# A change to a kernel

A Trainium2 kernel in raw Bass. Each change is traced through the code before it is run; then its result is given, and at the end why.

## The inputs

From the reference program:

~~~python
D_MODEL = 1024
BATCH = 1
SEQ = 1024
DEPTH = 1
GLA_HEADS = 4
GLA_DK = 64
GLA_DV = 128
GLA_RANK = 16
GLA_GATE_TEMP = 16.0
GLA_CHUNK = 64
GLA_WIDTH = GLA_HEADS * GLA_DV
DIFF_HEADS = 4
DIFF_DH = 64
DIFF_DV = 2 * DIFF_DH
DIFF_WIDTH = DIFF_HEADS * DIFF_DV
Q_BLOCK = 128
MIX_WIDTH = GLA_WIDTH + DIFF_WIDTH
REL_BUCKETS = 32
REL_MAX_DIST = 128
D_FF = 2816
CONV_WIDTH = 3
N_MOD = 6
EPS = 1e-6
IN_SIZES = (
    GLA_HEADS * GLA_DK,
    GLA_HEADS * GLA_DK,
    GLA_WIDTH,
    GLA_WIDTH,
    GLA_RANK,
    GLA_RANK,
    DIFF_HEADS * 2 * DIFF_DH,
    DIFF_HEADS * 2 * DIFF_DH,
    DIFF_WIDTH,
)
IN_TOTAL = sum(IN_SIZES)
_first_inputs = first_inputs
_narrow_inputs = first_inputs
DEPTH_2 = 2
GRID_W = 64
CTX_LEN = 256
MIX_WIDTH_2 = D_MODEL
S5_WIDTH = (3 * MIX_WIDTH_2) // 4
FNET_WIDTH = MIX_WIDTH_2 - S5_WIDTH
S5_H = 16
S5_GROUPS = S5_WIDTH // S5_H
S5_P = 64
FNET_GROUPS = 4
FNET_GW = FNET_WIDTH // FNET_GROUPS
POOL_WIDTH = MIX_WIDTH_2 // 2
CONV_K = 3
def setup_inputs(seed=0):
    out = dict(first_inputs(seed))
    for name, value in second_inputs(seed + 1).items():
        if name != "x":
            out[name + "_2"] = value
    return out
def setup_inputs(seed=0):
    import zlib
    import numpy as np
    out = dict(_drawn_inputs(seed))
    spreads = {}
    factors = {'diff_lambda_q1': 30.656,
     'diff_lambda_q2': 8.0,
     'ctx_2': 64.0,
     'c_ctx_2': 64.0,
     'norm_g_2': 8.0,
     'ada_b_2': 3.869,
     's5_lam_re_2': 64.0,
     's5_lam_im_2': 37.728,
     's5_log_step_2': 58.92,
     's5_b_re_2': 49.072,
     's5_b_im_2': 43.24,
     's5_c_re_2': 53.624,
     's5_c_im_2': 50.536,
     's5_d_2': 7.824,
     's5_glu_w_2': 2.905,
     's5_glu_b_2': 42.532,
     'pool_scale_2': 41.186,
     'final_g_2': 8.005}
    for name, (base, spread) in spreads.items():
        noise = np.random.default_rng([zlib.crc32(name.encode()), seed]).standard_normal(out[name].shape)
        drawn = base * np.exp(spread * noise) if base else spread * noise
        out[name] = __import__('jax').numpy.asarray(drawn.astype(out[name].dtype))
    for name, factor in factors.items():
        out[name] = (out[name] * factor).astype(out[name].dtype)
    return out
~~~

## The kernel

This version passes the check below. Parts that the changes do not touch are left out, as marked.

~~~python
import numpy as np
import concourse.bass as bass
from concourse import mybir
from contextlib import ExitStack
F32 = mybir.dt.float32
F32R = mybir.dt.float32r
ACT = mybir.ActivationFunctionType
ALU = mybir.AluOpType
P = 128
D = 1024
L = 1024
KD = D // P
# ... lines 13 to 27 left out
S5W = 768
K5 = S5W // P
GROUPS = 48
SH = 16
SP_ = 64
CT = 8
NC5 = LS // CT
NCTX = LC // CT
NLAT = L // CT
GB = 6
# ... lines 38 to 63 left out
def in_pairs(engine, n, body, after_first=lambda: None):
# ... lines 65 to 85 left out
        self.hi = [ctx.enter_context(nc.sbuf_tensor(f"w_hi{s}", [P, D], F32R)) for s in range(2)]
        self.lo = [ctx.enter_context(nc.sbuf_tensor(f"w_lo{s}", [P, D], F32R)) for s in range(2)]
        self.loaded = [ctx.enter_context(nc.semaphore(f"w_loaded{s}")) for s in range(2)]
# ... lines 89 to 98 left out
def project(nc, st, name, weights, n, kb, rhs_hi, rhs_lo, tokens, evacuator, evacuate, store=None, before=(), beside=None, stats=None,
            after=None, ahead=(), tail=None, late=False, early=0, vector_low=False, warm=0, open_gate=None):
# ... lines 101 to 116 left out
            def load(i):
                if i >= 2:
                    sp.wait_ge(st.split, base + i - 1)
                sp.dma_start(st.staged[i % 2][:, 0:widths[i]], units[i]).then_inc(st.loaded[i % 2], 16)
# ... lines 121 to 308 left out
    st.ready = len(ahead)
    st.late = late
    st.loads = [loads[0] + 16 * ((n + 1) // 2), loads[1] + 16 * (n // 2)]
# ... lines 312 to 318 left out
        self.nc, self.st, self.n, self.inputs, self.places = nc, st, n, inputs, places
# ... lines 320 to 410 left out
class PairInputs:
    KH = KD // 2
    def __init__(self, nc, g, ctx, name, norm, t1, t2, t3, hi, lo, strips_done):
        self.nc, self.norm, self.t1, self.t2, self.t3 = nc, norm, t1, t2, t3
        self.hi, self.lo, self.strips_done = hi, lo, strips_done
        self.t4 = (hi[:, 0:self.KH, BANK:L], lo[:, 0:self.KH, BANK:L])
        self.rise = ctx.enter_context(nc.sbuf_tensor(f"{name}_rise", [P, self.KH], F32))
        self.formed = ctx.enter_context(nc.semaphore(f"{name}_formed"))
        self.high_ready = ctx.enter_context(nc.semaphore(f"{name}_high"))
        self.low_ready = ctx.enter_context(nc.semaphore(f"{name}_low"))
    def products(self):
        hi, lo, half = self.hi, self.lo, self.KH
# ... lines 423 to 425 left out
        v, half, of = self.nc.vector, self.KH, self.norm.scaled_half
# ... lines 427 to 437 left out
        half, of = self.KH, self.norm.scaled_half
# ... lines 439 to 446 left out
        to = (self.t2, self.t1, self.t3, self.t4)[which]
        of = self.norm.scaled_half(0, self.KH) if which == 3 else to[2]
        self.nc.scalar.copy(to[0], of).then_inc(self.high_ready, 1)
    def low_of(self, dve, which):
        to, at = {2: (self.t2, 1), 3: (self.t3, 3), 1: (self.t1, 2), 4: (self.t4, 4)}[which]
# ... lines 452 to 455 left out
        of = self.norm.scaled_half(0, self.KH) if which == 4 else to[2]
# ... lines 457 to 460 left out
def odd_mixer(nc, g, st, x, rhs_hi, rhs_lo, y, work, before, inputs, ahead, open_gate, spilled):
    S = 4
# ... lines 463 to 466 left out
    n, N = len(ALONE), len(PAIRS)
# ... lines 468 to 476 left out
    taps = lambda k, j: g.vecs[:, VEC["conv_w2"] + 4 * k + j:VEC["conv_w2"] + 4 * k + j + 1]
    halves = (slice(0, BANK), slice(BANK, L))
    with ExitStack() as ctx:
# ... lines 480 to 482 left out
        loaded = ctx.enter_context(nc.semaphore("pool_loaded"))
# ... lines 484 to 511 left out
        def _(sp):
            def load(i):
                sp.dma_start(st.staged[i % 2][:, :], units[i]).then_inc(st.loaded[i % 2], 16)
# ... lines 515 to 802 left out
    st.ready = len(ahead)
    st.late = True
    st.taken += S
    st.loads = [loads[0] + 16 * (n // 2 + N), loads[1] + 16 * (n // 2 + N)]
class Store:
    def __init__(self, nc, ctx, name, tokens, to, back=None, left_open=None):
        self.places = [ctx.enter_context(nc.sbuf_tensor(f"{name}_place{s}", [P, tokens], F32)) for s in range(2)]
        self.stored = [(left_open or ctx).enter_context(nc.semaphore(f"{name}_stored{s}")) for s in range(2)]
        self.to, self.back, self.left_open = to, back, left_open is not None
class Norms:
    def __init__(self, nc, ctx):
# ... lines 814 to 864 left out
class InverseRms(Part):
    def __init__(self, nc, g, nm, ctx, name, x, kb, tokens, rstd=None, psum=None, squares=None, acc=None, cols=None, halved=False):
        self.nc, self.g, self.nm, self.x, self.kb = nc, g, nm, x, kb
        self.tiles = tokens // P
        self.sq = squares
        if squares is None:
            self.sq = [ctx.enter_context(nc.sbuf_tensor(f"sq_{name}{s}", [P, tokens], F32))[:, :] for s in range(2)]
        self.acc = acc
        if acc is None:
            self.acc = ctx.enter_context(nc.sbuf_tensor(f"acc_{name}", [P, tokens], F32))[:, :]
        self.rstd, self.in_sbuf, self.placed0 = rstd, rstd is not None, nm.n_placed
        nm.n_placed += self.in_sbuf
        if cols is None:
            cols = ctx.enter_context(nc.sbuf_tensor(f"rms_cols_{name}", [P, whole_lines(tokens // P)], F32))[:, 0:tokens // P]
        self.cols = cols
        if psum is None:
            psum = ctx.enter_context(nc.psum_tensor(f"ps_{name}", [P, -(-tokens // BANK) * BANK], F32))
# ... lines 882 to 908 left out
        nc, nm = self.nc, self.nm
# ... lines 910 to 964 left out
class HalvedRms:
    HALVES = (slice(0, BANK), slice(BANK, L))
    TILES = BANK // P
    def __init__(self, nc, g, nm, ctx, name, x, psum, squares, acc, residual_psum, evacuate):
        self.nc, self.g, self.nm, self.x, self.ps, self.sq, self.acc = nc, g, nm, x, psum, squares, acc
        self.last_ps, self.evacuate = residual_psum, evacuate
        self.cols = ctx.enter_context(nc.sbuf_tensor(f"rms_cols_{name}", [P, whole_lines(TT)], F32))[:, 0:TT]
        self.strips0, self.added0, self.n0 = nm.n_strips, nm.n_added, nm.n_halved
        nm.n_strips += KD - 1
        nm.n_added += KD - 1
        nm.n_halved += 1
# ... lines 976 to 983 left out
        nc, nm = self.nc, self.nm
# ... lines 985 to 1034 left out
class SplitHalves(Part):
    def __init__(self, nc, g, nm, st, ctx, name, x, weight, scale, shift, hi, lo, rms, t):
        self.nc, self.g, self.nm, self.st, self.x, self.t, self.rms = nc, g, nm, st, x, t, rms
        self.gain = ctx.enter_context(nc.sbuf_tensor(f"gain_{name}", [P, whole_lines(KD)], F32))[:, 0:KD]
        self.weight, self.scale, self.shift, self.hi, self.lo = weight, scale, shift, hi, lo
        self.split0, self.gain0, self.scaled0 = nm.n_split, nm.n_gains, nm.n_scaled
        nm.n_split += 2 * KD
        nm.n_gains += 1
        nm.n_scaled += 2 * KD
        self.strips, self.taken, self.loaded = st.strips, st.taken, st.loads[1]
# ... lines 1045 to 1066 left out
        nc, nm, st = self.nc, self.nm, self.st
# ... lines 1068 to 1086 left out
        st = self.st
# ... lines 1088 to 1099 left out
        st, nc = self.st, self.nc
# ... lines 1101 to 1121 left out
class SplitHalvesKept(SplitHalves):
    def __init__(self, nc, g, nm, st, ctx, name, x, weight, scale, shift, hi, lo, rms, kept):
        super().__init__(nc, g, nm, st, ctx, name, x, weight, scale, shift, hi, lo, rms, None)
        self.kept = kept.rearrange("p a (b t) -> p (a b) t", t=BANK)
# ... lines 1126 to 1131 left out
class ScaleSplit(Part):
    def __init__(self, nc, g, nm, ctx, name, x, kb, weight, scale, shift, hi, lo, rstd, t, halved=False):
        self.nc, self.g, self.nm, self.x, self.kb, self.t, self.rstd = nc, g, nm, x, kb, t, rstd
        self.gain = ctx.enter_context(nc.sbuf_tensor(f"gain_{name}", [P, whole_lines(kb)], F32))[:, 0:kb]
        self.weight, self.scale, self.shift, self.hi, self.lo = weight, scale, shift, hi, lo
        self.split0, self.gain0, self.scaled0 = nm.n_split, nm.n_gains, nm.n_scaled
        self.half0, self.halved = nm.n_half_split, halved
        self.half_scaled0 = nm.n_half_scaled
        nm.n_half_scaled += halved
        nm.n_half_split += halved
        nm.n_split += kb
        nm.n_gains += 1
        nm.n_scaled += kb
# ... lines 1145 to 1148 left out
        nc, nm, t = self.nc, self.nm, self.t
# ... lines 1150 to 1180 left out
class RunningRms(InverseRms):
    def __init__(self, nc, g, nm, ctx, name, x, kb, tokens, psum, squares, cols=None):
        super().__init__(nc, g, nm, ctx, name, x, kb, tokens, None, psum, squares, squares[0], cols)
        self.warm = True
        nm.n_strips, nm.n_added = self.strips0, self.added0
        self.squared = ctx.enter_context(nc.semaphore(f"squared_{name}"))
        self.counted = ctx.enter_context(nc.semaphore(f"counted_{name}"))
# ... lines 1188 to 1197 left out
class NormaliseSplit(Part):
    def __init__(self, nc, g, nm, ctx, name, x, kb, weight, scale, shift, hi, lo, rms, t, summed=False, inverted=False, also=None):
        self.nm, self.rms, self.summed, self.inverted, self.also = nm, rms, summed, inverted, also
        self.split = ScaleSplit(nc, g, nm, ctx, name, x, kb, weight, scale, shift, hi, lo, rms.rstd, t, rms.halved)
        self.kb, self.split0, self.half0 = kb, self.split.split0, self.split.half0
# ... lines 1203 to 1227 left out
class SplitParts(Part):
    def __init__(self, nc, nm, x, kb, hi, lo, halved=False, open_gate=None):
        self.open_gate = open_gate
        self.nc, self.nm, self.x, self.kb, self.hi, self.lo = nc, nm, x, kb, hi, lo
        self.split0, self.half0, self.halved = nm.n_split, nm.n_half_split, halved
        nm.n_half_split += halved
        nm.n_split += kb
# ... lines 1235 to 1261 left out
class OpenGate:
    def __init__(self, nc, st, ctx, name, k, ps, function, bias, out, other):
        self.nc, self.st, self.k, self.ps, self.function, self.bias, self.out, self.other = nc, st, k, ps, function, bias, out, other
        self.activated = ctx.enter_context(nc.semaphore(f"{name}_gate_activated"))
        self.multiplied = ctx.enter_context(nc.semaphore(f"{name}_gate_multiplied"))
        self.strips = None
# ... lines 1268 to 1275 left out
class OpenPair:
    def __init__(self, nc, ctx, name, k, z, out):
        self.nc, self.k, self.out, self.both = nc, k, out, z
        self.z = (z[:, 0, :], z[:, 1, :])
        self.activated = ctx.enter_context(nc.semaphore(f"{name}_gates_activated"))
        self.multiplied = ctx.enter_context(nc.semaphore(f"{name}_gates_multiplied"))
# ... lines 1282 to 1286 left out
class LoadStrips(Part):
    def __init__(self, x, dram, loaded, scalar_reads=False, behind=None):
        self.behind = behind
        self.x, self.dram, self.loaded, self.scalar_reads = x, dram, loaded, scalar_reads
# ... lines 1291 to 1330 left out
class S5Parameters:
# ... lines 1332 to 1336 left out
    def __init__(self, nc, g, f, ctx, par):
        def tile(name, cols, dt=F32):
            return ctx.enter_context(nc.sbuf_tensor(name, [P, cols], dt))[:, :]
# ... lines 1340 to 1346 left out
        self.loaded = ctx.enter_context(nc.semaphore("s5_par_in_loaded"))
# ... lines 1348 to 1364 left out
        for to, name in ((self.b_in, "s5_b"), (self.par[:, 2 * GROUPS * SH:4 * GROUPS * SH], "s5_c")):
# ... lines 1366 to 1494 left out
        to, x, y, op = (("bb_re", b_re, b_im, ALU.subtract), ("bb_im", b_im, b_re, ALU.add))[half]
# ... lines 1496 to 1501 left out
def front(nc, g, st, nm, lam, x_in, mixed, cond):
    PIECES = 4
    HALF = KD // 2 * BANK
    with ExitStack() as ctx:
# ... lines 1506 to 1516 left out
        row = [ctx.enter_context(nc.sbuf_tensor(f"ada_row{s}", [P, BANK], F32)) for s in range(PIECES)]
# ... lines 1518 to 1612 left out
def projections(nc, g, st, x_in, qk, fwd, mixed, kst_tok, decay, norm, hi, lo, cond, image_stored):
# ... lines 1614 to 1620 left out
    PIECES = 8
# ... lines 1622 to 1634 left out
    with ExitStack() as ctx:
# ... lines 1636 to 1649 left out
        stored = g.early("v_stored")
# ... lines 1651 to 1896 left out
    st.ready = 0
    st.loads = [loads[0] + 16 * ((n + 1) // 2), loads[1] + 16 * (n // 2)]
def gla_mixer(nc, g, mixed, kd, vtok, qk, fwd, kst_tok, decay, states):
# ... lines 1900 to 1903 left out
    with ExitStack() as ctx:
# ... lines 1905 to 1938 left out
        def gated_qk(d, s, h):
            row, by_dir = slice(DK * h, DK * h + DK), qk if d else fwd
# ... lines 1941 to 1944 left out
        def _(sp):
            def back(to, at, n, loaded):
# ... lines 1947 to 1980 left out
        def _(pe):
            def update(u):
# ... lines 1983 to 1985 left out
                for n in range(HALF * half, HALF * half + HALF):
                    tile, row, at = n // 2, CHUNK * (n % 2), (n // 2 % 4) * P
# ... lines 1988 to 2002 left out
            def outputs(n):
# ... lines 2004 to 2014 left out
                for d in range(2):
                    for c in range(2):
                        for h in range(2):
                            row, tok = slice(DK * h, DK * h + DK), t * P + c * CHUNK
# ... lines 2019 to 2107 left out
class BiasLine:
    def __init__(self, nc, g, ctx, onehot, line):
        self.nc, self.g, self.onehot, self.line = nc, g, onehot, line
        self.table = ctx.enter_context(nc.sbuf_tensor("rel_table", [BUCKETS, HEADS], F32))
        self.loaded = g.early("bias_loaded")
        self.looked_up = g.early("bias_looked_up")
        self.copied = g.early("bias_copied")
        self.stored = g.early("bias_line_stored")
    def load(self, act):
        act.dma_start(self.table[:, :], self.g.dram["rel_table"]).then_inc(self.loaded, 16)
        act.dma_start(self.onehot, self.g.dram["onehot"]).then_inc(self.loaded, 16)
# ... lines 2119 to 2134 left out
def diff_lambda(nc, g, lam, ctx):
# ... lines 2136 to 2138 left out
    loaded = g.early("lambda_loaded")
    by_dve = g.early("lambda_by_dve")
    by_act = g.early("lambda_by_act")
    def load(act):
        act.dma_start(rows[:, :, :].rearrange("p a d -> p (a d)"), g.dram["lambda"].to_broadcast([P, 4 * DK])).then_inc(loaded, 16)
# ... lines 2144 to 2158 left out
class Positions(Part):
    def __init__(self, nc, g, ctx, room):
        self.nc, self.g = nc, g
        self.row, self.part, self.step = room[:, 0, :].bitcast(mybir.dt.int32), room[:, 1, :].bitcast(mybir.dt.int32), room[:, 2:4, :]
        self.loaded = g.early("pos_loaded")
        self.by_dve = g.early("pos_by_dve")
# ... lines 2165 to 2185 left out
def general_bias(nc, g, image_stored):
# ... lines 2187 to 2189 left out
    with ExitStack() as ctx:
        def tile(name, shape, dt=F32):
            return ctx.enter_context(nc.sbuf_tensor(name, shape, dt))
# ... lines 2193 to 2198 left out
        loaded = g.early("general_loaded")
        prepared = g.early("general_prepared")
        by_dve = g.early("general_by_dve")
        stored = g.early("general_stored")
# ... lines 2203 to 2255 left out
def diff_attention(nc, g, st, mixed, kd, vtok, lam, image_stored):
    N = HEADS * TT
    base, loads = st.strips, tuple(st.loads)
    with ExitStack() as ctx:
        def tile(name, shape):
            return ctx.enter_context(nc.sbuf_tensor(name, shape, F32))
# ... lines 2262 to 2321 left out
        def _(pe):
            def scores(n):
                h = n // TT
                pe.wait_ge(q_ready, n + 1)
                for half in range(2):
                    if n:
                        pe.wait_ge(biased, 2 * n - 1 + half)
                    for i in range(2):
                        row, piece = slice(DK * i, DK * i + DK), half ^ (i * n % 2)
# ... lines 2331 to 2474 left out
    st.ready = 2
class ChunksBack:
    def __init__(self, nc, g, ctx, u, norm, spilled, most, last):
        self.nc, self.g, self.u, self.norm, self.spilled, self.most, self.last = nc, g, u, norm, spilled, most, last
    def load(self, sp, i):
        if i == 0:
            sp.wait_ge(self.spilled, 16)
            sp.wait_ge(self.norm.nm.scaled, self.norm.split.scaled0 + KD)
        n = P // SH
        rows = self.g.dram["u"][i * P:(i + 1) * P, :, :]
        for j in range(CT):
            sp.dma_start(self.u[j * SH:(j + 1) * SH, i * n:(i + 1) * n, :], rows[:, j, :].rearrange("(g h) c -> h g c", h=SH)).then_inc(self.most if i < K5 - 1 else self.last, 16)
# ... lines 2487 to 2493 left out
    def wait_last(self, pe):
        pe.wait_ge(self.last, 16 * CT)
class StepMatrices:
    N = GROUPS // MB
    OPS = 12
    def __init__(self, nc, g, ctx, room, par):
        def tile(name, shape):
            return ctx.enter_context(nc.sbuf_tensor(name, shape, F32))
        self.nc, self.g = nc, g
        self.of = par_views(par)
        self.bp = tile("s5_bp", [P, 2, MB, CT, SH])
        self.cp = room[:, 0:2 * MB * SLOTS * SH].rearrange("p (c i e h) -> p c i e h", c=2, i=MB, h=SH)
        self.bt, self.taps = tile("s5_bt", [P, 2, MB, P]), tile("s5_taps", [SH, MB, 2 * CT - 1, SH])
# ... lines 2507 to 2528 left out
    def store_lags(self, sp, b, lags):
        groups = slice((b % 2) * MB, (b % 2 + 1) * MB)
        for j in lags:
            sp.dma_start(self.g.dram["toeplitz"][b // 2, j * SH:(j + 1) * SH, groups, :],
                         self.taps[:, :, CT - 1 - j:2 * CT - 1 - j, :].rearrange("p i e h -> p i (e h)")).then_inc(self.taps_stored, 16)
    def all_stored(self, sp):
        sp.wait_ge(self.cp_stored, 16 * self.N)
        sp.wait_ge(self.bt_stored, 16 * self.N)
        sp.wait_ge(self.taps_stored, 16 * CT * self.N)
# ... lines 2538 to 2541 left out
    def product(self, pool, b, out, at, x, y, op, steps):
        v, (xa, ya), (xb, yb) = self.nc.gpsimd, x, y
# ... lines 2544 to 2548 left out
        v.tensor_tensor(out, wide(xa), stretched(ya), ALU.mult).then_inc(self.by_pool, 1)
# ... lines 2550 to 2580 left out
    def tap(self, pe, b, ps):
        for i in range(MB):
            for c, name in enumerate(("bb_re", "bb_im")):
                for d, a in ((0, 0), (1, SLOTS - CT)):
                    row = slice(SP_ * d, SP_ * d + SP_)
# ... lines 2586 to 2589 left out
    def take_taps(self, dve, b, ps):
# ... lines 2591 to 2593 left out
        if b:
            dve.wait_ge(self.taps_stored, 16 * CT * b)
# ... lines 2596 to 2600 left out
        v.tensor_tensor(here, kt[0][:, :, 0:SH], self.skip[:, b * MB:(b + 1) * MB, :], ALU.add).then_inc(self.taken, 1)
        dve.wait_ge(self.taken, 2 * b + 1)
        v.tensor_tensor(here, here, kt[1][:, :, P - SH:P], ALU.add).then_inc(self.taken, 1)
class SecondAda:
    FIRST = 12
    PIECES = 12
# ... lines 2607 to 2609 left out
    def __init__(self, nc, g, ctx, cond, w):
        self.nc, self.g, self.cond = nc, g, cond
        self.w = w
        self.acc = [ctx.enter_context(nc.sbuf_tensor(f"ada2_acc{s}", [P, 2, BANK], F32)) for s in range(2)]
        self.loaded = [ctx.enter_context(nc.semaphore(f"ada2_loaded{s}")) for s in range(2)]
        self.weighted = ctx.enter_context(nc.semaphore("ada2_weighted"))
        self.summed = ctx.enter_context(nc.semaphore("ada2_summed"))
        self.modulated = ctx.enter_context(nc.semaphore("ada2_modulated"))
# ... lines 2618 to 2623 left out
    def load(self, sp, q):
        if q >= 2:
            sp.wait_ge(self.weighted, self.ops(q - 1))
        sp.dma_start(self.w[q % 2], self.g.dram["w_ada"][self.FIRST + q // 4, :, (q % 4) * self.WIDE:(q % 4 + 1) * self.WIDE]
                     ).then_inc(self.loaded[q % 2], 16)
# ... lines 2629 to 2661 left out
class SplitAhead:
# ... lines 2663 to 2666 left out
    def __init__(self, nc, g, ctx, room, mats):
        self.nc, self.g, self.mats = nc, g, mats
        self.room, self.hi = room[0:2], [r.bitcast(F32R) for r in room[2:4]]
        self.loaded = [g.middle(f"fz_ahead_loaded{s}") for s in range(2)]
        self.high = g.middle("fz_ahead_high")
        self.low = g.middle("fz_ahead_low")
        self.stored = [g.middle(f"fz_ahead_stored{s}") for s in range(2)]
    def sync(self, sp, i):
        if i in self.STORE:
            q = self.STORE[i]
            sp.wait_ge(self.low, q + 1)
            sp.dma_start(self.g.dram["fz_lo"][q], self.room[q % 2]).then_inc(self.stored[q % 2], 16)
        for q in self.LOAD.get(i, ()):
# ... lines 2680 to 2682 left out
            if q >= 2:
                sp.wait_ge(self.stored[q % 2], 16 * (q // 2))
            sp.dma_start(self.room[q % 2], self.g.dram["w_fz"][q + 2]).then_inc(self.loaded[q % 2], 16)
# ... lines 2686 to 2694 left out
    def all_stored(self, engine):
        for s in range(2):
            engine.wait_ge(self.stored[s], 16 * (KD // 2))
def gated_ffn(nc, g, st, x, hi, lo, ps_dn, before, t_gate, t_val, a_hi, a_lo, mats, ada, ahead, ps_up, context, into, early):
# ... lines 2699 to 2714 left out
    with ExitStack() as ctx:
# ... lines 2716 to 2906 left out
        def _(dve):
# ... lines 2908 to 2924 left out
            def taps(j, which, t):
# ... lines 2926 to 2966 left out
    st.ready = len(ahead)
    st.loads = [loads[0] + 16 * (n // 2), loads[1] + 16 * (n // 2)]
class IntoBlockTwo:
    BY_POOL = KD // 2
    def __init__(self, nc, g, ctx, x, first, second, sq, spilled):
        self.nc, self.g, self.x, self.first, self.second, self.sq, self.spilled = nc, g, x, first, second, sq, spilled
        self.scaled = ctx.enter_context(nc.semaphore("x2_scaled"))
        self.by_pool = ctx.enter_context(nc.semaphore("x2_coded_by_pool"))
        self.by_dve = ctx.enter_context(nc.semaphore("x2_coded_by_dve"))
        self.row = sq[0][0:1, :]
        self.in_row = ctx.enter_context(nc.semaphore("x2_in_row"))
        self.row_by_act = ctx.enter_context(nc.semaphore("x2_row_by_act"))
        self.row_by_dve = ctx.enter_context(nc.semaphore("x2_row_by_dve"))
        self.squared = ctx.enter_context(nc.semaphore("x2_squared"))
# ... lines 2981 to 2991 left out
    def vector(self, dve):
# ... lines 2993 to 3002 left out
        self.nc.vector.tensor_copy(self.row[:, BANK:L], self.second.ps[0:1, BANK:L]).then_inc(self.row_by_dve, 1)
# ... lines 3004 to 3009 left out
    def squares(self, act):
# ... lines 3011 to 3014 left out
        self.nc.scalar.copy(self.row[:, 0:BANK], self.second.ps[0:1, 0:BANK]).then_inc(self.row_by_act, 1)
# ... lines 3016 to 3034 left out
class ContextNorm:
    SUMS, APPLY = KF - 3, KF - 2
    def __init__(self, nc, g, ctx, xc, room, weight, scale, shift):
        self.nc, self.g, self.xc, self.weight, self.scale, self.shift = nc, g, xc, weight, scale, shift
        self.sq = [r.rearrange("p c n -> p (c n)").rearrange("p (k t) -> p k t", t=LC) for r in room]
        self.cols = ctx.enter_context(nc.sbuf_tensor("context_cols", [P, LC // P], F32))
        self.gain = ctx.enter_context(nc.sbuf_tensor("context_gain", [P, KD], F32))
        self.loaded = ctx.enter_context(nc.semaphore("context_loaded"))
        self.squared = ctx.enter_context(nc.semaphore("context_squared"))
        self.added = ctx.enter_context(nc.semaphore("context_added"))
        self.summed = ctx.enter_context(nc.semaphore("context_summed"))
        self.inverted = ctx.enter_context(nc.semaphore("context_inverted"))
# ... lines 3047 to 3049 left out
    def load(self, sp):
        sp.dma_start(self.xc, self.g.dram["ctx"].rearrange("(k p) t -> p k t", p=P)).then_inc(self.loaded, 16)
# ... lines 3052 to 3069 left out
    def mean(self, dve, ps):
        dve.wait_ge(self.summed, 1)
        self.nc.vector.tensor_scalar(self.cols[:, :], ps[:, 0:LC // P], 1.0 / D, EPS, ALU.mult, ALU.add).then_inc(self.inverted, 1)
# ... lines 3073 to 3092 left out
class SplitContext(Part):
    def __init__(self, nc, ctx, xc, hi, lo):
        self.nc, self.xc, self.hi, self.lo = nc, xc, hi, lo
        self.high = ctx.enter_context(nc.semaphore("context_high"))
        self.low = ctx.enter_context(nc.semaphore("context_low"))
# ... lines 3098 to 3107 left out
    def wait(self, pe, i):
        pe.wait_ge(self.low, i + 1)
def bt_rooms(lo, hi):
    return [r[:, MB * k:MB * k + MB, 0:LC] for r in (lo, hi) for k in range(2)]
# ... lines 3112 to 3118 stand in the diff
    base, loads, taken = st.strips, tuple(st.loads), st.taken
    rhs_hi, rhs_lo = hi[:, :, LC:LS], lo[:, :, LC:LS]
    u_f, free_hi, free_lo = over_hi[:, :, 0:LC], over_hi[:, :, LC:LS], over_lo[:, :, LC:LS]
    low = over_lo[:, :, 0:LC]
    first_room, room = bt_rooms(lo[:, :, 0:LC].bitcast(F32), hi[:, :, 0:LC].bitcast(F32)), bt_rooms(over_lo, over_hi)
# ... lines 3124 to 3159 left out
    with ExitStack() as ctx:
        t1 = ctx.enter_context(nc.sbuf_tensor("s5_t1", [P, 2, GROUPS], F32))
        t2 = ctx.enter_context(nc.sbuf_tensor("s5_t2", [P, 2, GROUPS], F32))
# ... lines 3163 to 3178 left out
        by_act = ctx.enter_context(nc.semaphore("fnet_by_act"))
        folded = ctx.enter_context(nc.semaphore("fnet_folded"))
        y_stored = ctx.enter_context(nc.semaphore("fnet_stored"))
        loaded = [ctx.enter_context(nc.semaphore(f"s5_out_loaded{s}")) for s in range(ROOMS)]
# ... lines 3183 to 3189 stand in the diff
        FNET_IN = 2 + HT
        FNET_OUT = FNET_IN + 1
        block = ctx.enter_context(nc.Block())
        @block.sync
        def _(sp):
            def weights(i, s):
                sp.dma_start(st.staged[s][:, :], g.dram["w_fz"][i]).then_inc(st.loaded[s], 16)
            back.load_last(sp)
            for b in range(slots, UP):
                sp.wait_ge(updated, b - (slots - 1))
                load_bt(nc, g, sp, b, room[b % slots], bt_loaded[b % slots])
# ... lines 3201 to 3210 left out
            for i in range(2):
                sp.wait_ge(st.split, base + n - 1 + i)
                sp.dma_start(st.staged[i][:, 0:width], g.dram["w_glu"][i]).then_inc(st.loaded[i], 16)
# ... lines 3214 to 3216 left out
            for i in range(2 * S):
                row = slice(64 * (i % 2), 64 * (i % 2) + 64)
                sp.dma_start(fw[row, i // 2, 64 * (i % 2):64 * (i % 2) + 64], g.dram["fnet_w"][i]).then_inc(w_loaded, 16)
# ... lines 3220 to 3224 left out
            def load(b):
                s = b % ROOMS
                sp.dma_start(cp_room[s], g.dram["cp"][b].rearrange("p c i n -> p (c i n)").rearrange("p (r t) -> p r t", t=cp_room[s].shape[-1])
                             ).then_inc(loaded[s], 16)
                sp.dma_start(tap_room[s], g.dram["toeplitz"][b].rearrange("p i n -> p (i n)").rearrange("p (r t) -> p r t", t=tap_room[s].shape[-1])
                             ).then_inc(loaded[s], 16)
            load(0)
            load(1)
# ... lines 3233 to 3235 left out
            load(2)
            for b in range(ROOMS, N):
                sp.wait_ge(done, b - ROOMS + 1)
                load(b)
# ... lines 3240 to 3248 stand in the diff
                pool.wait_ge(st.hi_ready, base + i + 1)
                pool.wait_ge(low_loaded[i % 2], 16 * ((i - S) // 2) + 16)
                nc.gpsimd.memset(mark[:, i - S:i - S + 1], 0.0).then_inc(st.split, 1)
            pool.wait_ge(st.done, base + n)
            nc.gpsimd.memset(u_m[:, :, 0:1], 0.0)
            nc.gpsimd.memset(fw, 0.0).then_inc(cleared, 1)
            pool.wait_ge(gathered[1], 2)
# ... lines 3256 to 3260 left out
        def _(pe):
# ... lines 3262 to 3271 left out
            back.wait_most(pe)
            for b in range(UP):
                q, k = b % slots, b % 2
                if (b + 1) * MB > (K5 - 1) * (P // SH) >= b * MB:
                    back.wait_last(pe)
                pe.wait_ge(bt_loaded[q], 16 * (b // slots) + 16)
# ... lines 3278 to 3353 left out
        def _(act):
# ... lines 3355 to 3363 left out
            back.wait_stored(act)
# ... lines 3365 to 3388 left out
            def gelu(b, s, turn, first):
                act.wait_ge(done, b + 1)
                if not first:
                    act.wait_ge(stored[s], turn * 16)
                nc.scalar.activation(y[s].rearrange("p i c -> p (i c)"), ps_b[:, s, 0:GB * NLAT], ACT.Gelu_apprx_tanh).then_inc(gelued, 1)
            def put(b, s):
                act.wait_ge(gelued, b + 1)
                act.dma_start(g.dram["y"][:, bass.ds(b * GB, GB), :], y[s]).then_inc(stored[s], 16)
            def batch(b, s, turn, first):
                if not first:
                    act.wait_ge(done, b - 1)
                nc.scalar.copy(states[s][lower, 0, :, :], of(lower, NCTX, b, 0)).then_inc(gathered[0], 1)
                if not (first and s == 0):
                    gelu(b - 1, 1 - s, turn - 1 + s, first)
                    put(b - 1, 1 - s)
            act.wait_ge(stepped, SCANNED)
            in_pairs(act, N, batch)
            gelu(N - 1, (N - 1) % 2, (N - 1) // 2, False)
            put(N - 1, (N - 1) % 2)
        @block.vector
        def _(dve):
            back.wait_stored(dve)
            nc.vector.memset(hist[:, 0, :, :], 0.0).then_inc(stepped, 1)
# ... lines 3412 to 3435 left out
            def gather(b):
# ... lines 3437 to 3442 left out
                last.then_inc(gathered[1], 1)
# ... lines 3444 to 3453 left out
                if 2 <= b < 2 + S:
                    fold(b - 2)
    st.strips += n
    st.ready = 2
# ... lines 3458 to 3465 stand in the diff
        nm.n_split += K5
    def in_order(self, k):
# ... lines 3468 to 3477 stand in the diff
            for c, done in ((slice(0, NLAT // 2), self.nm.half_high), (slice(NLAT // 2, NLAT), self.nm.hi_ready)) if k == 0 else (
                    (slice(0, NLAT), self.nm.hi_ready),):
                self.nc.scalar.copy(self.plain(self.hi, k)[:, c, :], self.in_order(k)[:, c, :]).then_inc(done, 1)
    def low(self, k, c):
        return self.nc.vector.tensor_tensor(self.plain(self.lo, k)[:, c, :], self.in_order(k)[:, c, :],
                                            self.plain(self.hi, k)[:, c, :].bitcast(F32), ALU.subtract)
    def vector(self, dve):
        dve.wait_ge(self.nm.half_high, self.half0 + 1)
        self.low(0, slice(0, NLAT // 2)).then_inc(self.nm.half_split, 1)
        dve.wait_ge(self.nm.hi_ready, self.split0 + 1)
        self.low(0, slice(NLAT // 2, NLAT)).then_inc(self.nm.split, 1)
        for k in range(1, K5):
            dve.wait_ge(self.nm.hi_ready, self.split0 + k + 1)
            self.low(k, slice(0, NLAT)).then_inc(self.nm.split, 1)
def store_output(nc, g, st, x, rms):
    with ExitStack() as ctx:
        scaled = ctx.enter_context(nc.semaphore("out_scaled"))
        stored = ctx.enter_context(nc.semaphore("out_stored"))
# ... lines 3496 to 3524 left out
        def _(sp):
            for h in range(2):
                for k in range(KD):
                    sp.wait_ge(scaled, h * KD + k + 1)
                    sp.dma_start(g.dram["out"][k * P:(k + 1) * P, rms.HALVES[h]], x[:, k, rms.HALVES[h]]).then_inc(stored, 16)
            sp.wait_ge(stored, 2 * 16 * KD)
class Tiles:
    pass
def build(nc, dram, stop=None):
    g, f = Tiles(), Tiles()
    g.dram = dram
    whole = ExitStack()
    with whole:
        def tile(ctx, name, shape, dt=F32, side="left"):
            return ctx.enter_context(nc.sbuf_tensor(name, shape, dt, side=side))
        def semaphore(name):
            return whole.enter_context(nc.semaphore(name))
# ... lines 3542 to 3549 left out
        nm = Norms(nc, whole)
        x_loaded = [semaphore(f"x_loaded{i}") for i in range(2)]
        x_spilled, z_loaded, yf_loaded = semaphore("x_spilled"), semaphore("z_loaded"), semaphore("yf_loaded")
        u_most, u_last = semaphore("s5_u_loaded"), semaphore("s5_u_last_loaded")
        bt_loaded = [semaphore(f"s5_bt_loaded{s}") for s in range(4)]
# ... lines 3555 to 3587 left out
        st = Streams(nc, whole)
        st.g, st.nm = g, nm
# ... lines 3590 to 3638 left out
            a_hi, a_lo = ([tile(ctx, f"ff_{n}{s}", [P, L], F32R) for s in range(2)] for n in ("hi", "lo"))
# ... lines 3640 to 3662 left out
        with ExitStack() as ctx:
            parts = ctx.enter_context(ExitStack())
            hi, lo = tile(parts, "e_hi", [P, KD, LS], F32R), tile(parts, "e_lo", [P, KD, LS], F32R)
            with ExitStack() as inner:
                def chunked(i, s, ps):
                    return nc.vector.tensor_copy(to_u.places[s][:, :].rearrange("p (j c) -> p j c", j=CT),
                                                 ps.rearrange("p (c j) -> p j c", j=CT))
# ... lines 3670 to 3672 left out
                back = ChunksBack(nc, g, inner, u, latents, x_spilled, u_most, u_last)
                rooms = bt_rooms(lo[:, :, 0:LC].bitcast(F32), hi[:, :, 0:LC].bitcast(F32))
                def first_matrices(act):
                    for b, room in enumerate(rooms):
                        load_bt(nc, g, act, b, room, bt_loaded[b])
                to_u = Store(nc, inner, "u", LS, lambda i: g.dram["u"][bass.ds(i * P, P), :, :].rearrange("p j c -> p (j c)"),
                             back.load, left_open=ctx)
                back.stored = to_u.stored[(K5 - 1) % 2]
                project(nc, st, "u", g.dram["w_u"], K5, KD, hi, lo, LS, "vector", chunked, to_u,
                        before=(context, latents), ahead=[g.dram["w_fz"][i] for i in range(2)], tail=first_matrices, warm=7)
            entering.close()
# ... lines 3684 to 3702 stand in the diff
            def mix(dve, k):
                nc.vector.tensor_tensor(y[:, k, :], x[:, k, :], sig[:, k, :], ALU.mult)
            tabled = ctx.enter_context(nc.semaphore("sigmoid_table"))
            class SigmoidTable(Part):
                def scalar(self, act):
                    nc.scalar.activation(sig[:, 0, 0:1], g.ones[:, 0:1], ACT.Sigmoid).then_inc(tabled, 1)
            class GateInputs:
# ... lines 3710 to 3719 left out
                def vector(self, dve, i):
# ... lines 3721 to 3728 left out
                    nc.vector.tensor_tensor(by_step, by_step, ya[:, i, :].rearrange("p (t c) -> p c t", t=CT), ALU.mult).then_inc(gated, 1)
                    dve.wait_ge(gated, i + 1)
            room = open_gates.enter_context(nc.psum_tensor("ps_glu_last", [P, L], F32))
# ... lines 3732 to 3779 left out
def _strips(w):
    k, n = w.shape
    return np.ascontiguousarray(w.reshape(k // P, P, n // P, P).transpose(2, 1, 0, 3).reshape(n // P, P, k))
def _columns(a):
    return np.asarray(a).reshape(-1, P).T
# ... lines 3785 to 3790 left out
def _constants():
# ... lines 3792 to 3805 left out
    c["consts"] = np.concatenate([np.asarray(p, np.float32) for p in parts], axis=1)
    t = np.arange(L)
    turn = 2 * np.pi * ((t[:, None] * t[None, :]) % L) / L
    both = np.stack([np.cos(turn), -np.sin(turn)]) / np.sqrt(L * 64.0)
    c["dft"] = both.reshape(2, TT, P, L).transpose(1, 2, 0, 3).astype(np.float32)
    rel = np.arange(-(L - 1), L)
    onehot = np.zeros((BUCKETS, LINE), np.float32)
    onehot[_bucket(rel), np.arange(2 * L - 1)] = 1.0
    c["onehot"] = onehot
    order = list(range(BUCKETS // 2 - 1, -1, -1)) + list(range(BUCKETS // 2 + 1, BUCKETS))
    c["edges"] = np.array([[rel[_bucket(rel) == b].min() for b in order]], np.float32)
    inv = [1.0 / (np.minimum(t + w // 2, L) - np.maximum(t - w // 2, 0)) for w in POOL_WINDOWS]
    c["pool_inv"] = np.stack(inv).astype(np.float32)
    return c
def _layout(i):
    a = {k: np.asarray(v) for k, v in i.items()}
    d = {}
    by_place = np.arange(S5W).reshape(GROUPS, SH).T.reshape(-1)
    d["x"] = a["x"][0].T
    d["ctx"] = a["ctx_2"][0].T
    d["vecs"] = np.concatenate([_columns(v) for v in (
        a["c"], a["c_2"], a["c_ctx_2"], a["b_ada"], a["ada_b_2"], a["attn_norm_w"], a["gla_dec_b_fwd"], a["gla_dec_b_bwd"],
        a["gla_norm_w"], a["diff_norm_w"], a["ffn_norm_w"], a["conv_w"], a["conv_b"], a["final_norm_w"], a["norm_g_2"])]
        + [np.tile(a["s5_d_2"][0].T, (CT, 1))]
        + [_columns(v) for v in (a["s5_glu_b_2"][:, by_place], a["pool_scale_2"], a["conv_w_2"], a["final_g_2"])], axis=1)
    w = np.concatenate([a["w_ada"][0], a["ada_w_2"][0], a["ada_w_2"][1]], axis=1)
    d["w_ada"] = w.reshape(KD, P, -1, BANK).transpose(2, 1, 0, 3).reshape(-1, P, KD * BANK)
    w = a["w_in"][0]
    pad = np.zeros((D, 16), w.dtype)
    lr = [w[:, 1536:1552], pad, w[:, 1552:1568], pad, pad, pad, pad, pad]
    d["w_in"] = _strips(np.concatenate([w[:, 0:512], w[:, 1024:1536], w[:, 1568:2592]] + lr, axis=1))
    d["w_v"] = _strips(np.concatenate([w[:, 512:1024], w[:, 2592:3104]], axis=1))
    d["dec_w"] = np.stack([a["gla_dec_w_fwd"][0], a["gla_dec_w_bwd"][0]])
    d["rel_table"], d["rel_row"] = a["rel_bias_table"], a["rel_bias_table"].reshape(1, -1)
    d["positions"] = a["positions"]
    d["pos_columns"] = a["positions"].reshape(TT, P)[:, ::-1].T
    d["lambda"] = np.concatenate([a[f"diff_lambda_{n}"][0] for n in ("q1", "k1", "q2", "k2")])[None, :]
    d["w_out"] = _strips(a["w_out"][0])
    up, down = _strips(a["w_up"][0]), a["w_down"][0].reshape(KF, P, D)
    units = [up[0], up[KF]]
    for j in range(1, KF):
        units += [up[j], down[j - 1], up[KF + j]]
    d["w_ff"] = np.stack(units + [down[KF - 1]])
    w = a["even_w_in_2"][0]
    d["w_u"], d["w_fz"] = _strips(w[:, 0:S5W]), _strips(np.concatenate([w[:, S5W:D], w[:, D:][:, by_place], w[:, D + S5W:]], axis=1))
    state = lambda v: v[0].transpose(0, 2, 1).reshape(P, GROUPS)
    step = np.repeat(a["s5_log_step_2"][0], SP_, axis=0)
    d["s5_lam"] = np.concatenate([state(a["s5_lam_re_2"]), state(a["s5_lam_im_2"]), step], axis=1)
    b = lambda v: v[0].transpose(0, 2, 1, 3).reshape(P, GROUPS * SH)
    c = lambda v: v[0].transpose(0, 3, 1, 2).reshape(P, GROUPS * SH)
    d["s5_b"] = np.concatenate([b(a["s5_b_re_2"]), b(a["s5_b_im_2"])], axis=1)
    d["s5_c"] = np.concatenate([c(a["s5_c_re_2"]), c(a["s5_c_im_2"])], axis=1)
    d["fnet_w"] = a["fnet_w_2"][0]
    d["w_glu"] = _strips(a["s5_glu_w_2"][0][by_place][:, by_place])
    d["w_eo"] = _strips(np.concatenate([a["even_w_out_2"][0, by_place], a["even_w_out_2"][0, S5W:]]))
    w = a["odd_w_in_2"][0]
    d["w_opc"], d["w_ox"], d["w_ob"], d["w_oz"] = (_strips(w[:, m:n]) for m, n in ((0, D), (D, 1536), (1536, 2048), (2048, 3072)))
    d["pool_w"] = a["pool_w_2"][0]
    d["w_oo"] = _strips(a["odd_w_out_2"][0])
    return {k: np.ascontiguousarray(v) for k, v in d.items()}
SCRATCH = {"line": (HEADS, LINE), "bias": (HEADS, L, L), "bt": (GROUPS // GB, GB // MB, P, 2 * MB * P), "cp": (GROUPS // GB, P, 2, GB, P),
           "taps": (SH, GROUPS, (2 * CT - 1) * SH), "u": (S5W, CT, NC5), "y": (P, GROUPS, NLAT), "z": (KD, P, L),
           "yf": (KD - K5, P, L), "x2": (D, L)}
def program(nc, arrays, stop=None):
    dram = {n: nc.dram_tensor(f"in_{n}", v.shape, mybir.dt.int32 if v.dtype == np.int32 else F32, kind="ExternalInput").ap() for n, v in arrays.items()}
    dram.update({n: nc.dram_tensor(f"scratch_{n}", shape, F32).ap() for n, shape in SCRATCH.items()})
    dram["out"] = nc.dram_tensor("out_x", (D, L), F32, kind="ExternalOutput").ap()
    build(nc, dram, stop)
def kernel(**inputs):
# ... lines 3875 to 3880 left out
    return np.ascontiguousarray(r.results[0]["out_x"].T)[None]
~~~

## The check

Each version is built for the chip and then run in the instruction-level simulator with its race detector on. The run must end, and the outputs must be finite and agree with the reference within bounds. A version can fail by a data race, a semaphore race, a deadlock, NaN or inf, wrong values, a read of memory that it has not written, or a refusal by the build. The simulator fills memory that was never written with NaN and refuses most reads of bytes that still belong to an earlier tile. The race detector takes semaphore waits and drains, with what follows from them, as order. Queue order serves between TensorE's matmuls and transposes, except in the row-tile case below; on another engine it does not order a compute instruction's write after an earlier compute instruction's read, whatever the distance. It also counts as data races, when nothing orders them, two engines on one PSUM bank and 32-partition quadrant, reads included; two matmuls from different row tiles of one tiling mode into one bank and quadrant; and two Pool instructions in which different Q7 cores both read or both write the same 16 partitions, the cores being counted from each operand's start partition. A wait on an engine's compute instruction covers its earlier compute instructions. Most reads of SBUF or PSUM bytes last written under another tensor's name are refused, padding included.

## Change 1, to the kernel above

~~~diff
--- before.py
+++ after.py
@@ -3112,7 +3112,7 @@
 def load_bt(nc, g, engine, b, room, loaded):
     return engine.dma_start(room, g.dram["bt"].rearrange("b k p n -> (b k) p n")[bass.ds(b, 1), :, :]
                             .rearrange("a p (r n) -> p (a r) n", n=LC)).then_inc(loaded, 16)
-def scan_and_outputs(nc, g, f, st, u, hist, hi, lo, over_hi, over_lo, back, bt_loaded):
+def scan_and_outputs(nc, g, f, st, u, hist, hi, lo, over_hi, over_lo, back, bt_loaded, stored, gelu_inputs):
     N, UP = GROUPS // GB, GROUPS // MB
     S = 2
     n = S + KD
@@ -3183,7 +3183,6 @@
         gathered = [ctx.enter_context(nc.semaphore(f"s5_gathered_{d}")) for d in ("fwd", "bwd")]
         done = ctx.enter_context(nc.semaphore("s5_out_done"))
         gelued = ctx.enter_context(nc.semaphore("s5_gelued"))
-        stored = [ctx.enter_context(nc.semaphore(f"s5_out_stored{s}")) for s in range(2)]
         lower, upper = slice(0, SP_), slice(SP_, P)
         STEPS = NC5 - 1
         SCANNED = 1 + 4 * STEPS
@@ -3240,9 +3239,10 @@
             for i in range(S):
                 sp.wait_ge(folded, 3 * (i + 1))
                 sp.dma_start(g.dram["yf"][i], yf[i]).then_inc(y_stored, 16)
-            for s in range(2):
-                sp.wait_ge(stored[s], 16 * (N // 2))
             sp.wait_ge(y_stored, 16 * S)
+            for x in gathered:
+                sp.wait_ge(x, N)
+            gelu_inputs.load_early(sp)
         @block.gpsimd
         def _(pool):
             for i in range(S, n):
@@ -3458,8 +3458,8 @@
     st.taken += n
     st.loads = [loads[0] + 16 * (n // 2), loads[1] + 16 * (n // 2)]
 class LoadGelu(Part):
-    def __init__(self, nc, g, nm, ctx, ya, hi, lo):
-        self.nc, self.g, self.nm, self.ya, self.hi, self.lo = nc, g, nm, ya, hi, lo
+    def __init__(self, nc, g, nm, ctx, ya, stored):
+        self.nc, self.g, self.nm, self.ya, self.stored = nc, g, nm, ya, stored
         self.loaded = [ctx.enter_context(nc.semaphore(f"ya_loaded{k}")) for k in range(K5)]
         self.split0, self.half0, self.halved = nm.n_split, nm.n_half_split, True
         nm.n_half_split += 1
@@ -3468,10 +3468,19 @@
         return self.ya[:, bass.ds(k, 1), :].rearrange("p a (t c) -> p c (a t)", t=CT)
     def plain(self, x, k):
         return x[:, bass.ds(k, 1), :].rearrange("p a (c t) -> p c (a t)", t=CT)
+    def split_into(self, hi, lo):
+        self.hi, self.lo = hi, lo
+    def load(self, sp, k):
+        last = (P * (k + 1) - 1) // (GB * SH)
+        for b in (last - 1, last):
+            sp.wait_ge(self.stored[b % 2], 16 * (b // 2 + 1))
+        chunks = self.g.dram["y"].rearrange("p g c -> (p g c)").rearrange("(t k p c) -> k p t c", t=CT, p=P, c=NLAT)
+        sp.dma_start(self.ya[:, k, :].rearrange("p (t c) -> p t c", t=CT), chunks[k]).then_inc(self.loaded[k], 16)
+    def load_early(self, sp):
+        for k in range(K5 - 1):
+            self.load(sp, k)
     def sync(self, sp):
-        chunks = self.g.dram["y"].rearrange("p g c -> (p g c)").rearrange("(t k p c) -> k p t c", t=CT, p=P, c=NLAT)
-        for k in range(K5):
-            sp.dma_start(self.ya[:, k, :].rearrange("p (t c) -> p t c", t=CT), chunks[k]).then_inc(self.loaded[k], 16)
+        self.load(sp, K5 - 1)
     def scalar(self, act):
         for k in range(K5):
             act.wait_ge(self.loaded[k], 16)
@@ -3684,19 +3693,22 @@
             hist = tile(scanning, "s5_hist", [P, NC5 + 1, 2, GROUPS], side="right")
             parts.close()
             over_hi, over_lo = tile(ctx, "over_hi", [P, KD, LS]), tile(ctx, "over_lo", [P, KD, LS])
-            scan_and_outputs(nc, g, f, st, u, hist, hi, lo, over_hi, over_lo, back, bt_loaded)
+            ya = nc.alloc_sbuf_tensor_at("ya", [P, K5, L], F32, offset=nc._sbuf_addr_for_side("left"))
+            y_stored = [semaphore(f"s5_out_stored{s}") for s in range(2)]
+            gelu = LoadGelu(nc, g, nm, whole, ya[:, :, :], y_stored)
+            scan_and_outputs(nc, g, f, st, u, hist, hi, lo, over_hi, over_lo, back, bt_loaded, y_stored, gelu)
         scanning.close()
         if stop == "s5":
             return
         y = tile(whole, "y_even", [P, KD, L], side="right")
         open_gates = whole.enter_context(ExitStack())
         with ExitStack() as ctx:
-            ya, sig = tile(ctx, "ya", [P, K5, L]), tile(ctx, "glu", [P, K5, L])
+            lo, sig = tile(ctx, "ya_lo", [P, K5, L], F32R), tile(ctx, "glu", [P, K5, L])
             yf = tile(ctx, "y_fnet", [P, KD - K5, L])
             loads = (LoadStrips(x[:, :, :], g.dram["z"].rearrange("k p t -> (k p) t"), z_loaded),
                      LoadStrips(yf[:, :, :], g.dram["yf"].rearrange("k p t -> (k p) t"), yf_loaded))
-            hi, lo = tile(ctx, "ya_hi", [P, K5, L], F32R), tile(ctx, "ya_lo", [P, K5, L], F32R)
-            gelu = LoadGelu(nc, g, nm, ctx, ya[:, :, :], hi, lo)
+            hi = tile(ctx, "ya_hi", [P, K5, L], F32R)
+            gelu.split_into(hi, lo)
             gated = ctx.enter_context(nc.semaphore("even_gated"))
             def gate(i, s, ps):
                 return nc.scalar.activation(sig[:, i, :], ps, ACT.Sigmoid, bias=g.vecs[:, i + VEC["glu_b"]:i + VEC["glu_b"] + 1])
~~~

### Trace

1. Hunks in the diff's order.
 - `scan_and_outputs` gains the parameters `stored` and `gelu_inputs`.
 - The local pair `s5_out_stored0/1` goes. The pair now comes from `build`, on `whole`.
 - The end of the SP stream loses both `sp.wait_ge(stored[s], 16 * (N // 2))`. It gains waits on `gathered[0]` and `gathered[1]` for N, then `gelu_inputs.load_early(sp)`.
 - `LoadGelu.__init__` takes `stored` instead of `hi, lo`; `split_into` sets those later.
 - `load(sp, k)` waits on two batches' stores, then loads chunk k from `dram["y"]` into `ya[:, k, :]`. `load_early` does k = 0 to 4 and `sync` does k = 5.
 - In `build`, `ya` is placed at a fixed address above `over_lo`. `LoadGelu` is created before the scan, and the `ya` and `ya_lo` tiles change places.

2. Constants: GROUPS = 48 and GB = 6 give N = 8 batches. SH = 16, CT = 8, NLAT = 128, K5 = 6, P = 128. Batch b writes groups 6b to 6b+5, by `act.dma_start(g.dram["y"][:, bass.ds(b * GB, GB), :], y[s]).then_inc(stored[s], 16)`, with s = b % 2. Batch 7 writes groups 42 to 47 on all 128 rows of scratch y, shape (128, 48, 128).

3. Space and placement of `ya`. `over_hi` and `over_lo` take 8·1280·4 = 40960 bytes each, 81920 together. The later context holds `ya_lo` 24576, `glu` 24576, `y_fnet` 8192 and `ya_hi` 24576, which is 81920. If both contexts start at the same left address, those four end exactly where the fixed `ya` begins. Tiles of the left-out lines that might be put above them are not printed. Nothing printed overlaps.

4. Does `ya` lie on live bytes while the scan block runs? The fixed address is above `over_lo`, where `s5_t1` and `s5_t2` are then allocated, and `s5_hist` may reach down from the right. The scan temporaries serve the steps. Forward gathers follow `act.wait_ge(stepped, SCANNED)`; `gathered` at 8 on both counters means that the last gather has finished reading `hist`. That reads as the intended guard. Other left-side tiles of lines 3163 to 3178 are left out, so this place stays without a finding.

5. Counters of `nm`. `LoadGelu` now takes `split0 = nm.n_split` before the scan. The printed parts of the scan count on `st` only (`st.strips += n`, `st.taken += n`), and its pool stream uses `st.hi_ready`. No printed constructor that moves `n_split` comes between the old place and the new one. `split_into(hi, lo)` runs before `scalar` and `vector` use these names. The bases agree.

6. Semaphore values of `stored`. `stored[0]` rises to 16, 32, 48, 64 for batches 0, 2, 4, 6, and `stored[1]` likewise for 1, 3, 5, 7. Before reuse of slot s, `gelu` does `act.wait_ge(stored[s], turn * 16)`, so two stores of one slot are never in flight together. An SP wait for 16·(b//2+1) can be met only by batch b's store and those before it. The semaphores outlive both contexts on `whole`, so the later `sync` still sees them. No semaphore race.

7. Which batches does each load wait for? `last = (P * (k + 1) - 1) // (GB * SH)`, with GB·SH = 96.
 - k = 0: 127 // 96 = 1, batches 0 and 1.
 - k = 1: 2, batches 1 and 2.
 - k = 2: 383 // 96 = 3, batches 2 and 3.
 - k = 3: 511 // 96 = 5, batches 4 and 5.
 - k = 4: 639 // 96 = 6, batches 5 and 6.
 - k = 5: 767 // 96 = 7, batches 6 and 7.
 Stores are taken one after another per slot, so a later value covers the earlier ones of that parity. The formula is right if channel number = group·16 + h. Is that the order in which a chunk reads y?

8. The load's view is `rearrange("p g c -> (p g c)").rearrange("(t k p c) -> k p t c", t=CT, p=P, c=NLAT)`. The outer row of y is j·16 + h, as `self.u[j * SH:(j + 1) * SH, ...]` lays out u, and the length per t is 16·48·128 elements. Within one t, the row number k·128 + p therefore equals h·48 + g, with the group running fastest. The weights confirm it: `by_place = np.arange(S5W).reshape(GROUPS, SH).T.reshape(-1)` is h major and g minor, and `w_glu` is permuted with it. So channel number = h·48 + g, and the premise of step 7 is false.

9. By hand for k = 0: rows 0 to 127 are h = 0 with g = 0..47, h = 1 with g = 0..47, and h = 2 with g = 0..31. The load reads groups 42 to 47, which batch 7 writes, and groups 12 to 41 of batches 2 to 6. It waits for batches 0 and 1 only. For k = 2: rows 256 to 383 are h = 5 from g = 16 on, all of h = 6, and h = 7 with g = 0..47; groups 42 to 47 again. For k = 4: rows 512 to 639 start at h = 10, g = 32 and end at h = 13, g = 15; they again hold groups 42 to 47, with waits for 5 and 6. Every chunk needs all eight batches.

10. Does another wait close it? The added `for x in gathered: sp.wait_ge(x, N)` is met by the gathers of batch 7. In `batch(7, ...)` ScalarE issues the copy with `then_inc(gathered[0], 1)` first and only afterwards `gelu(6, ...)` and `put(6, ...)`; `gelu(7)` and `put(7)` come after the loop. So `gathered` at 8 precedes the stores of 6 and 7. `y_stored` in this block concerns `yf` only. The `done` wait for `load(b)` ends at b = 7 with value 4. The old end waits on `stored` for 64 are removed. No path orders store 7 before loads 0 to 4.

11. Could the queues order them? The store is issued from ACT and the loads from SP. The Trainium skill's page "DMA: Bandwidth & Descriptors" says that DMAs are ordered for a dependent reader only by waiting on the first one's completion semaphore. So ACT's store of batch 7 into y and SP's reads of the same DRAM bytes are unordered, and in the likely timing chunk 0 reads groups 42 to 47 before they are written.

12. The remaining place: `sync` loads k = 5 after waits for `stored[0]` at 64 and `stored[1]` at 64. That covers all batches and is sound. It comes after the early loads and cannot mend them.

13. Weighing. The missing order between the store of batch 7 and the loads of chunks 0 to 4 holds on every schedule. Its by-products would be stale or unwritten scratch values read into `ya`, then NaN or wrong outputs. The race is expected as the first report. Possible clashes at the fixed address rest on unprinted tiles and weigh less. The forecast is a data race on the DRAM scratch y.

Verdict before the run: it fails with a data race (chance of passing: 4 in 100).

### Result

The version failed with a data race.

~~~text
RaceCondition: Single-core race (core 0)
READ(scratch_y) without proper synchronization with prior op WRITE(scratch_y) that updates s5_out_stored0 to 48, but this READ only waited on s5_out_stored0 >= 32 since its last clear or decrement (8 increments before that are not counted). Both are SDMA packets (numbered per (queue, engine) ring, over the whole run, in the order their producers registered them): prior is packets on HWDGE queue of Activation (qActDynamicHW) engines 0,1,2,3,4,5,6,7,8,9,10,11,12,13,14,15 (#12 on engine 0); current is packets on HWDGE queue of SP (qSPDynamicHW) engines 0,1,2,3,4,5,6,7,8,9,10,11,12,13,14,15 (#571  [cut]
Prior Instruction I-15250 : ACT DMACopy out=[dt.float32@scratch_y_set:R[Activation_tmp_15248][[6144, 128], [1, 768]], R64[Activation_bcreg1_lo:Activation_bcreg1_hi]] in=[dt.float32@over_hi_set+4096:[[10240, 128], [1, 768]], R64[Activation_bcreg1_lo:Activation_bcreg1_hi]] queue=qActDynamicHW mode=Copy oob_is_err=True cce_op=AluOpType.bypass single_packet=False ant_dge_precooked=True  update:S[s5_out_stored0]+=16
Current Instruction I-14303 :  SP DMACopy wait:S[s5_out_stored1]>=16 out=[dt.float32@ya_14166_set:[[6144, 128], [128, 8], [1, 128]]] in=[dt.float32@scratch_y_set:[[128, 128], [98304, 8], [1, 128]]] queue=qSPDynamicHW mode=Copy oob_is_err=True cce_op=AluOpType.bypass single_packet=False ant_dge_precooked=True  update:S[ya_loaded0]+=16
~~~

## Trying a fix

Steps 8 to 10 found this. Chunk 0 (`ya_loaded0`) waited only for `s5_out_stored1` at 16; the known 32 on `s5_out_stored0` leaves out batch 4's store, which brings 48. Every chunk needs both counters at 64, and `load` is the place that serves all six.

~~~diff
--- before.py
+++ after.py
@@ -3472,7 +3472,6 @@
         self.hi, self.lo = hi, lo
     def load(self, sp, k):
-        last = (P * (k + 1) - 1) // (GB * SH)
-        for b in (last - 1, last):
-            sp.wait_ge(self.stored[b % 2], 16 * (b // 2 + 1))
+        for s in range(2):
+            sp.wait_ge(self.stored[s], 16 * (GROUPS // GB // 2))
         chunks = self.g.dram["y"].rearrange("p g c -> (p g c)").rearrange("(t k p c) -> k p t c", t=CT, p=P, c=NLAT)
         sp.dma_start(self.ya[:, k, :].rearrange("p (t c) -> p t c", t=CT), chunks[k]).then_inc(self.loaded[k], 16)
~~~

Four stores per slot bring each counter to 64, so all groups of y have landed before any chunk is read. ScalarE issues both last stores without waiting for anything that SP does after these waits, so no circular wait arises. The five early loads stay in the scan block. The remaining risk is the fixed `ya` address over scan temporaries: the store waits imply that the last GELU and its matmuls are done, and `gathered` covers `hist`, but left-out tiles may still clash. Chance of passing: 82 in 100.

The patched version passed the check.

The run confirms the repair in the simulator; the patched version was not run on a chip. It cures the fault and adds no unneeded order, since any 128 consecutive rows hold all 48 groups. It gives up loading any chunk while the last batches are still being stored. "waited only for `s5_out_stored1` at 16" is false: `load` also waited for `s5_out_stored0` at 16, for batch 0. The pass shows no clash at the fixed `ya` address.

## Why change 1 failed

The inherited 32 comes, likely, from `gathered` at 8: batch 7's gather follows ScalarE's wait for `stored[0]` at 32 before batch 4's GELU, and that covers batches 0 and 2 only. Before the change, `sp.wait_ge(stored[s], 16 * (N // 2))` for both slots stood ahead of every load.

The deciding rule is the one on the Trainium skill's page "DMA: Bandwidth & Descriptors": a DMA that reads what another DMA wrote needs the first one's completion semaphore at its full count. A chip could read stale y and compute wrong values (not run).

The trace in hindsight. The forecast was right. Steps 8 to 10 decided it: h-major rows, all groups in every chunk, and `gathered` no substitute for the stores. Step 9's "It waits for batches 0 and 1 only" counts the direct waits in `load` alone: `gathered` at 8 likely carries 32 for both slots, so for chunk 0 batches 0 to 3 are ordered and 4 to 7 are open. The trace followed batch 7, while the message names batch 4's store. Step 10's "value 4" is a guess, since ROOMS is not printed; `load(0)` to `load(2)` followed by `range(ROOMS, N)` suggests 3, hence likely 5. Step 3's "Nothing printed overlaps" can hold only for the later context, since step 4 itself puts `s5_t1` and `s5_t2` above `over_lo`, where `ya` begins. Steps 3 and 4 rested on left-out tiles; the patched version keeps that placement of `ya` and passes.

To carry over. When a load is moved ahead of a full wait and given per-batch waits, derive from the scratch tensor's actual row order which batches each load reads, and count inherited waits as well as direct ones.
